# A change to a kernel

A Trainium2 kernel in raw Bass. Each change is traced through the code before it is run; then its result is given, and at the end why.

## The inputs

From the reference program:

~~~python
D_MODEL = 1024
BATCH = 1
SEQ = 256
DEPTH = 2
HEAD_DIM = 64
HEADS_A = 8
VDIM_A = 2 * HEAD_DIM
WIDTH_A = HEADS_A * VDIM_A
DILATED_GROUPS = ((128, 1), (512, 4), (2048, 16))
N_GROUPS_B = 3
HEADS_PER_GROUP_B = 4
HEADS_B = N_GROUPS_B * HEADS_PER_GROUP_B
WIDTH_B = HEADS_PER_GROUP_B * HEAD_DIM
D_FF = 4 * D_MODEL
ROPE_THETA = 500000.0
ROT_FRACTION = 4
Q_BLOCK = 128
EPS = 1e-6
NEG_INF = -1e30
Q_A_COLS = HEADS_A * 2 * HEAD_DIM
K_A_COLS = HEADS_A * 2 * HEAD_DIM
V_A_COLS = HEADS_A * VDIM_A
QKV_B_COLS = HEADS_B * HEAD_DIM
GATE_COLS = 2 * D_MODEL
IN_COLS = Q_A_COLS + K_A_COLS + V_A_COLS + 3 * QKV_B_COLS + GATE_COLS
IN_SPLITS = (
    Q_A_COLS,
    Q_A_COLS + K_A_COLS,
    Q_A_COLS + K_A_COLS + V_A_COLS,
    Q_A_COLS + K_A_COLS + V_A_COLS + QKV_B_COLS,
    Q_A_COLS + K_A_COLS + V_A_COLS + 2 * QKV_B_COLS,
    Q_A_COLS + K_A_COLS + V_A_COLS + 3 * QKV_B_COLS,
)
DEPTH_2 = 1
CTX_LEN = 256
GRID_W = 64
HY_WIDTH = 512
HY_BANDS = 16
def setup_inputs(seed=0):
    out = dict(first_inputs(seed))
    for name, value in second_inputs(seed + 1).items():
        if name != "x":
            out[name + "_2"] = value
    return out
def setup_inputs(seed=0):
    import zlib
    import numpy as np
    out = dict(_drawn_inputs(seed))
    spreads = {}
    factors = {'norm_mix_g': 6.361,
     'qk_gain_a': 8.0,
     'lambda_a': 5.119,
     'subln_g_a': 4.854,
     'qk_gain_b': 8.0,
     'gate_bias': 8.0,
     'norm2_post_2': 4.232,
     'hy_conv_b_2': 33.172,
     'hy_ffn_b1_2': 24.168,
     'hy_ffn_b2_2': 30.2,
     'hy_freq_2': 64.0,
     'rw_w_up_2': 2.823,
     'rw_ln_g_2': 50.43,
     'rw_ln_b_2': 200.0,
     'norm1_pre_2': 3.863,
     'norm1_post_2': 6.365,
     'hy_ffn_w1_2': 8.0,
     'hy_ffn_w2_2': 8.0,
     'hy_ffn_w3_2': 8.0,
     'rw_a0_2': 4.477,
     'rw_r_k_2': 2.817,
     'rw_k_k_2': 3.422}
    for name, (base, spread) in spreads.items():
        noise = np.random.default_rng([zlib.crc32(name.encode()), seed]).standard_normal(out[name].shape)
        drawn = base * np.exp(spread * noise) if base else spread * noise
        out[name] = jnp.asarray(drawn.astype(out[name].dtype))
    for name, factor in factors.items():
        out[name] = (out[name] * factor).astype(out[name].dtype)
    return out
~~~

## The kernel

This version passes the check below. Parts that the changes do not touch are left out, as marked.

~~~python
from contextlib import ExitStack
import numpy as np
import concourse.bass as bass
from concourse import mybir
F32 = mybir.dt.float32
I32 = mybir.dt.int32
ALU = mybir.AluOpType
ACT = mybir.ActivationFunctionType
AX = mybir.AxisListType
P = 128
D = 1024
KT = D // P
SEQ = 256
# ... lines 14 to 44 left out
def vector_columns():
# ... lines 46 to 54 left out
    for name, n in (("c", 8), ("c_lat", 8), ("c_ctx", 8), ("mod_b", 48), ("norm1_pre", 8), ("norm1_post", 8),
# ... lines 56 to 58 left out
                    ("inv_freq", 1), ("keep_row0", 1), ("only_row0", 1), ("ones", 1), ("rot_sign", 1), ("not_row0", 1), ("eps", 1), ("rw_eps", 1), ("stack", 32)):
# ... lines 60 to 155 left out
def weight_chunks():
# ... lines 157 to 199 left out
    cols("wo2", "w_out_2", 0, 0, D)
# ... lines 201 to 359 left out
class Jobs:
    def __init__(self):
        self.order, self.at, self.count, self.last_job_of_chunk = [], {}, {"v": 0, "s": 0}, {}
        self.row, self.before = {}, []
        add = self.add
        for tt in range(TT):
            for q in range(2):
                add(("xT", tt, q), "v")
# ... lines 368 to 452 left out
        self.before = now
# ... lines 454 to 472 left out
    def second_block(self):
# ... lines 474 to 534 left out
        for i in range(4):
            add(("wo2", i), "v", [("wo2", 0, i // 2)] if i % 2 else [])
        add(("norm", "post1", 0), "s")
        add(("norm", "moe", 0), "s")
# ... lines 539 to 582 left out
NORMS = [("mix", 0), ("mlp", 0), ("mix", 1), ("mlp", 1), ("ctx", 0), ("lat", 0), ("moe", 0)]
A_QK, A_VA, A_VB, A_GATES, A_OA, A_OB, A_WORK = 0, 7168, 9216, 10752, 14848, 16896, 17920
# ... lines 585 to 597 left out
def build(nc, t, out):
# ... lines 599 to 619 left out
    with ExitStack() as ctx:
        def sb(name, shape, dt=F32):
            return ctx.enter_context(nc.sbuf_tensor(name, shape, dt))
        def sem(name):
            return ctx.enter_context(nc.semaphore(name))
        ring = sb("ring", [P, SLOTS * SLOT])
        arena = sb("arena", [P, ARENA])
        xT = sb("xT", [P, KT, SEQ])
        hT = sb("hT", [P, 2, KT, SEQ])
# ... lines 629 to 634 left out
        amp = sb("amp", [P, 6, KT])
        lamv = sb("lamv", [P, 8])
        gains = sb("gains", [P, 8])
        stat = sb("stat", [P, 64])
# ... lines 639 to 653 left out
        eps = col("eps")
# ... lines 655 to 665 left out
        def mod_target(name, nl, c, n):
            to, bias = (mods[nl % 2], ("ada_b", nl)) if name == "ada" else (mod, "mod_b")
            return to[:, 4 * c:4 * c + 4, 0:n], wide(cols_of(bias)[:, 4 * c:4 * c + 4], n)
        def cond(i):
            return hT[:, 1, i].rearrange("p (a b) -> p a b", b=32)
        def wide(v, n):
            return v.unsqueeze(2).to_broadcast([v.shape[0], v.shape[1], n])
        def rep(v, n):
            return v.unsqueeze(1).to_broadcast([v.shape[0], n, v.shape[1]])
        slot_loaded = [sem(f"slot_loaded{i}") for i in range(EXPERT_SLOTS + OTHER_SLOTS)]
        bank_full = sem("bank_full")
        freed = {"v": sem("freed_vector"), "s": sem("freed_scalar")}
        vectors_loaded, const_loaded = sem("vectors_loaded"), sem("const_loaded")
        small_loaded, late_loaded = sem("small_loaded"), sem("late_loaded")
        x_loaded = sem("x_loaded")
        vector_chain, scalar_chain, pool_chain = sem("vector_chain"), sem("scalar_chain"), sem("pool_chain")
        angles_ready = sem("angles_ready")
        rope_ready = sem("rope_ready")
        cond_ready = sem("cond_ready")
        lam_sums = sem("lam_sums")
        lam_exp = sem("lam_exp")
        squares_ready = sem("squares_ready")
        scaled_ready = sem("scaled_ready")
        h_ready = sem("h_ready")
        qk_squared = sem("qk_squared")
        qk_normed = sem("qk_normed")
        qk_swapped = sem("qk_swapped")
        qk_turned = sem("qk_turned")
        qk_roped = sem("qk_roped")
        rowmax_a, weights_a = sem("rowmax_a"), sem("weights_a")
        oa_squared, oa_ready = sem("oa_squared"), sem("oa_ready")
        rowmax_b, exp_b, weights_b = sem("rowmax_b"), sem("exp_b"), sem("weights_b")
# ... lines 698 to 703 stand in the diff
        pads_zeroed, conv_done = sem("pads_zeroed"), sem("conv_done")
        filter_angle, filter_sin, abs_ready = sem("filter_angle"), sem("filter_sin"), sem("abs_ready")
        z_ready, product_ready, hyena_done = sem("z_ready"), sem("product_ready"), sem("hyena_done")
        lora_mixed, value_mixed, tanh_ready = sem("lora_mixed"), sem("value_mixed"), sem("tanh_ready")
        kk_raw, kk_squared, kk_ready = sem("kk_raw"), sem("kk_squared"), sem("kk_ready")
        kk_inverted = sem("kk_inverted")
        decay_sums, decay_exp, prep_done = sem("decay_sums"), sem("decay_exp"), sem("prep_done")
        first_operands = sem("first_operands")
        masks_ready = sem("masks_ready")
        inverse_begun, state_scaled, state_done = sem("inverse_begun"), sem("state_scaled"), sem("state_done")
        solve_loaded, unit_added, blocks_solved = sem("solve_loaded"), sem("unit_added"), sem("blocks_solved")
        bonus_in, y_done, y_squared, gate_in, yrw_ready = (sem("bonus_in"), sem("y_done"), sem("y_squared"),
                                                           sem("gate_in"), sem("yrw_ready"))
        x_mid = sem("x_mid")
        wo2_squared, mid_squared = sem("wo2_squared"), sem("mid_squared")
        logits_ready, aff_ready, slots_ready = sem("logits_ready"), sem("aff_ready"), sem("slots_ready")
        diag_ready, chosen, gate_spread, silu_ready = sem("diag_ready"), sem("chosen"), sem("gate_spread"), sem("silu_ready")
        xc_ready = sem("xc_ready")
        out_squared, out_summed, out_root, x_final = sem("out_squared"), sem("out_summed"), sem("out_root"), sem("x_final")
        def filled(eng, key, turns=0):
            n = jobs.at[key][0]
            eng.wait_ge(bank_full, n + 1 + turns * EXPERT_JOBS)
            return bank[n % BANKS]
        def emptied(eng, key, turns=0):
            _, e, k = jobs.at[key]
            eng.wait_ge(freed[e], k + 1 + turns * EXPERT_EMPTIED[e])
        class Emptier:
            def __init__(self, e):
                self.e, self.n = e, 0
            def __call__(self, ins, key):
                assert jobs.at[key][1:] == (self.e, self.n), (key, jobs.at[key], self.n)
                ins.then_inc(freed[self.e], 1)
# ... lines 736 to 751 left out
        def slot_space(n, width):
# ... lines 753 to 761 left out
            if k == state_slot:
                return hT[:, :].rearrange("p a b c -> p (a b c)")
# ... lines 764 to 810 left out
        spare = hT[:, 1].rearrange("p a b -> p (a b)")
# ... lines 812 to 819 left out
        def end_decay(g, cc):
            return stat[:, 34 + 8 * (g % 2):42 + 8 * (g % 2)].rearrange("p (a b) -> p a b", b=2)[:, :, cc]
# ... lines 822 to 829 left out
        def second_pool(pool, chain):
# ... lines 831 to 879 left out
            nc.gpsimd.tensor_tensor(ar(E_DIAG, KT, P), rep(ident, KT), wide(amp[:, 4, :], P), ALU.mult).then_inc(diag_ready, 1)
        def second_scalar(act, chain, free, norm, shifted):
            sc = nc.scalar
            def copy(key, out_, width=512, shape=None):
# ... lines 884 to 886 left out
                free(sc.activation(out_, b, ACT.Identity), key)
            def spectrum(m):
                copy(("fH", m), ar(B_HF + 512 * m, 512))
            norm("lat", 0, xT, lambda k: mod[:, k, 0:1], hT[:, 0], lambda: spectrum(0))
# ... lines 891 to 897 left out
            def raw(i):
                b = filled(act, ("rw", i))
                last = sc.activation(raw_tile(i)[:, 1:SEQ + 1], b[:, 0:SEQ], ACT.Identity)
                if 4 <= i < 13:
                    last = sc.activation(ar(R_RAWC, 9, PADW)[:, i - 4, 1:SEQ + 1], b[:, SEQ:512], ACT.Identity)
# ... lines 903 to 914 left out
            def gates(i):
                b = filled(act, ("gates2", i))
                free(sc.activation(ar(E_GATES + 512 * i, 512), b[:, :], ACT.Sigmoid), ("gates2", i))
            act.wait_ge(lora_mixed, 1)
            for s in SEQS:
                lw = ar(mixed_tile(s, "lora"), SEQ, parts=slice(0, 64))
                sc.activation(lw, lw, ACT.Tanh).then_inc(tanh_ready, 1)
            for what, g, *at in rwkv_steps():
# ... lines 923 to 926 left out
                elif what == "ksq":
                    act.wait_ge(kk_raw, g + 1)
                    filled(act, ("S", 0, 1) if g else ("iy", 3))
                    sc.activation(ar(R_SQ, 1024), ar(R_KK, 1024), ACT.Square).then_inc(kk_squared, 1)
# ... lines 931 to 934 left out
                elif what == "kk":
                    b = filled(act, ("kk", g))
                    free(sc.activation(ar(R_ROOT, SEQ), b[:, 0:SEQ], ACT.Sqrt), ("kk", g))
                elif what == "lora":
# ... lines 939 to 941 left out
                    for hf in range(2):
                        for half, to, bias in (("lw", R_LD, "w0"), ("la", R_A, "a0")):
                            b = filled(act, (half, g, hf))
                            for i in range(2):
                                ct = 2 * hf + i
                                last = sc.activation(ar(to + SEQ * ct, SEQ), b[:, SEQ * i:SEQ * i + SEQ], ACT.Sigmoid,
                                                     bias=col(bias, 4 * d + ct))
                            free(last, (half, g, hf))
                elif what == "exp":
# ... lines 951 to 958 left out
                    sc.activation(ar(operand(g, "AT"), 1024), at_in[0], ACT.Exp, scale=at_in[1])
                    sc.activation(ar(operand(g, "BT" if g == 1 else "KT"), 1024), bt_in[0], ACT.Exp, scale=bt_in[1])
                    if s == "lat":
                        sc.activation(ar(operand(g, "RT"), 1024), rt_in[0], ACT.Exp, scale=rt_in[1])
                    sc.activation(stat[:, 34 + 8 * d:42 + 8 * d], stat[:, 0:8], ACT.Exp).then_inc(decay_exp, 1)
                elif what == "BK":
                    for i, half in enumerate(("bT", "kT")):
                        copy((half, g, *at), turned_operands(at[0])[:, i], shape=P)
                elif what == "U0":
                    for par in range(2):
                        copy((what, g, *at, par), first_u[:, par], 256, 64)
                elif what == "U":
                    b = filled(act, (what, g, *at))
                    free(sc.activation(ar(R_U, 512), b[:, :], ACT.Identity), (what, g, *at))
                elif what == "T":
                    copy((what, g, *at), x_of(at[1]), shape=P)
                elif what == "XT":
                    copy((what, g, *at), xt_of(g, at[1]), shape=P)
                elif what == "pick":
                    copy((what, g), picked, P)
                elif what == "W6":
                    d = g % 2
                    rows = slice(64, 128) if d == 0 else slice(0, 64)
                    b = filled(act, (what, g, *at))
                    for par in range(2):
                        last = sc.activation(w_of(2 * at[0] + par)[rows, :, 0:64],
                                             b[rows, 256 * par:256 * par + 256].rearrange("p (a b) -> p a b", b=64), ACT.Identity)
                    free(last, (what, g, *at))
            lg = ar(mixed_tile("lat", "lg"), SEQ)
            sc.activation(lg, lg, ACT.Sigmoid).then_inc(gate_in, 1)
            act.wait_ge(y_done, 1)
            sc.activation(ar(R_SQ, 1024), ar(R_Y, 1024), ACT.Square).then_inc(y_squared, 1)
            gates(4)
            for hf in range(2):
                b = filled(act, ("gvar", hf))
# ... lines 994 to 1012 stand in the diff
                act.wait_ge(logits_ready, tt + 1)
                free(sc.activation(ar(E_AFF + N_EXP * tt, N_EXP), b[:, 0:N_EXP], ACT.Exp, bias=stat[:, tt:tt + 1],
                                   accum_out=stat[:, 2 + tt:3 + tt]), ("router", tt))
            for tt in range(TT):
                for q in range(2):
                    copy(("h2", tt, q), ar(E_H2, TT, D)[:, tt, 512 * q:512 * q + 512])
            sc.activation(stat[:, 62:63], eps, ACT.Silu)
            def expert(k0, more, done):
                for q in range(4):
                    b = filled(act, ("up1", k0, q), more)
                    done(sc.activation(raw_row(2 * q), b[:, :], ACT.Identity), ("up1", k0, q))
                    if q >= 1:
                        gate(k0, q - 1, more)
                    if q == 1:
                        for tt in range(TT):
                            b = filled(act, ("sl", k0, tt), more)
                            done(sc.activation(ar(E_SELT + P * tt, P), b[:, 0:P], ACT.Identity), ("sl", k0, tt))
                    if k0 == N_EXP - 1:
                        for half in range(2):
                            if q < 2:
                                copy(("xtok", q, half), ar(E_XTOK, TT, D)[:, q, 512 * half:512 * half + 512])
                            elif q == 2:
                                copy(("gain", half), ar(E_GAIN + 512 * half, 512))
                    if k0 == 1:
                        for j in GATHERED_AFTER[q]:
                            copy(("xe", j), ar(E_XE, KT, 512)[:, j])
                gate(k0, 3, more)
                if k0 == N_EXP - 1:
                    sc.activation(stat[:, 62:63], eps, ACT.Sqrt)
                down(k0, 1, more, done)
                if k0 == N_EXP - 1:
                    for q in range(3):
                        for tt in range(TT):
                            square_of_out(q, tt)
                down(k0, 3, more, done)
            def down(k0, q, more, done):
                b = filled(act, ("dn", k0, q), more)
                done(sc.activation(down_row(q), b[:, 0:256], ACT.Identity), ("dn", k0, q))
            def gate(k0, q, more):
                b = filled(act, ("eu", k0, q), more)
                sc.activation(ar(E_SL + 128 * q, 128), b[:, 0:128], ACT.Silu).then_inc(silu_ready, 1)
            def square_of_out(q, tt):
                emptied(act, ("cb", N_EXP - 1, q, tt if q >= 2 else None))
                return sc.activation(ar(E_SQ + 256 * (4 * tt + q), 256), ar(E_ACC, TT, D)[:, tt, 256 * q:256 * q + 256], ACT.Square,
                                     accum_out=stat[:, 16 + 4 * tt + q:17 + 4 * tt + q])
            for half in range(2):
                key = ("xc", 0, half)
                b = filled(act, key)[:, 0:2 * P].rearrange("p (a b) -> p a b", b=2 * CAP)
                sc.activation(ar(E_XC, KT, CAP)[:, 4 * half:4 * half + 4], b[:, :, 0:CAP], ACT.Identity)
                free(sc.activation(ar(E_XC1, KT, CAP)[:, 4 * half:4 * half + 4], b[:, :, CAP:2 * CAP], ACT.Identity), key)
            for k0 in range(FIRST_LOOPED):
                expert(k0, 0, free)
            with act.Fori(FIRST_LOOPED, N_EXP - 1) as e:
                expert(FIRST_LOOPED, e - FIRST_LOOPED, free.looped)
            free.skip(N_EXP - 1 - FIRST_LOOPED)
            expert(N_EXP - 1, 0, free)
            for tt in range(TT):
                square_of_out(3, tt).then_inc(out_squared, 1)
# ... lines 1071 to 1077 stand in the diff
            norm("lat", 0, xT, lambda k: amp[:, 0, k:k + 1], hT[:, 0])
            u = ar(B_U, HY_T, SEQ)
            for i in range(6):
                emptied(dve, ("hy", i))
                raw = hyena_raw(i)
                for j in range(2):
                    k = 2 * i + j
                    last = v.tensor_scalar(u[:, k], raw[:, j, 1:SEQ + 1], col("conv_w1", k), col("conv_b", k), ALU.mult, ALU.add)
                chain(last)
                for name, lo in (("conv_w0", 0), ("conv_w2", 2)):
                    for j in range(2):
                        k = 2 * i + j
                        last = v.scalar_tensor_tensor(out=u[:, k], in0=raw[:, j, lo:lo + SEQ], scalar=col(name, k), in1=u[:, k],
                                                      op0=ALU.mult, op1=ALU.add)
                    chain(last)
                dve.sem_inc(conv_done, 1)
            z = ar(B_Z, CT, SEQ)
            v.tensor_tensor(z, z, u[:, 4:8], ALU.mult).then_inc(z_ready, 1)
            emptied(dve, ("mod", 0, 8))
            chain(v.scalar_tensor_tensor(out=amp[:, 2, :], in0=mod[:, 32:40, 0], scalar=1.0, in1=cols_of("norm2_pre"),
                                         op0=ALU.add, op1=ALU.mult))
            for i, g, s in ((3, "norm1_post", 16), (4, "norm2_post", 40)):
                chain(v.tensor_tensor(amp[:, i, :], mod[:, s:s + 8, 0], cols_of(g), ALU.mult))
            keep = stat[:, 16:30]
            chain(v.tensor_tensor(keep, cols_of("mu0"), cols_of("mu1"), ALU.add))
            chain(v.tensor_scalar(keep, keep, -1.0, 1.0, ALU.mult, ALU.add))
            chain(v.tensor_scalar(stat[:, 30:34], cols_of("k_a"), -1.0, 1.0, ALU.mult, ALU.add))
            def mix(s, tiles):
                pairs = []
                for i in tiles:
                    if s == "lat":
                        pairs.append((raw_tile(i), ar(R_ZL, RW_T, SEQ)[:, i], i))
# ... lines 1110 to 1142 left out
            for ct in range(CT):
                b = filled(dve, ("iy", ct))
                free(v.tensor_scalar(y[:, ct], b[:, 0:SEQ], stat[:, 60 + ct:61 + ct], None, ALU.mult), ("iy", ct))
# ... lines 1146 to 1155 left out
            for what, g, *at in rwkv_steps():
# ... lines 1157 to 1169 left out
                elif what == "kinv":
# ... lines 1171 to 1173 left out
                    v.reciprocal(inv, inv).then_inc(kk_inverted, 1)
# ... lines 1175 to 1187 left out
                elif what == "centre":
                    chain(v.tensor_scalar(stat[:, 0:8], rows(c_, P)[:, :, P - 1], 0.5, None, ALU.mult))
                    chain(v.tensor_tensor(rows(c_, P), rows(c_, P), wide(stat[:, 0:8], P), ALU.subtract))
# ... lines 1191 to 1199 left out
                elif what == "mul":
                    bt, kt_, rt = (ar(operand(g, x), 1024) for x in ("BT", "KT", "RT"))
                    km = ar(R_C, CT, SEQ)
                    for ct in range(CT):
                        last = v.tensor_scalar(km[:, ct], ar(R_A, CT, SEQ)[:, ct], col("k_a", ct), stat[:, 30 + ct:31 + ct],
# ... lines 1205 to 1308 left out
                                            in1=v_[:, 2 * hf:2 * hf + 2], op0=ALU.mult, op1=ALU.mult), ("bonus", hf))
            y = ar(R_Y, CT, SEQ)
            for hf in range(2):
                b = filled(dve, ("gmean", hf))
                free(v.tensor_tensor(y[:, 2 * hf:2 * hf + 2], y[:, 2 * hf:2 * hf + 2], rows(b[:, :]), ALU.subtract), ("gmean", hf))
            emptied(dve, ("gmean", 1))
            dve.sem_inc(y_done, 1)
            emptied(dve, ("gvar", 1))
            chain(v.reciprocal(ar(R_ROOT, 1024), ar(R_ROOT, 1024)))
            chain(v.tensor_tensor(ar(R_Y, 1024), ar(R_Y, 1024), ar(R_ROOT, 1024), ALU.mult))
            for ct in range(CT):
                last = v.tensor_scalar(y[:, ct], y[:, ct], col("ln_g", ct), col("ln_b", ct), ALU.mult, ALU.add)
            chain(last)
            chain(v.tensor_tensor(y, y, kms, ALU.add))
            for hf in range(2):
                b = filled(dve, ("gup", hf))
                free(v.tensor_tensor(ar(R_YOUT, CT, SEQ)[:, 2 * hf:2 * hf + 2], y[:, 2 * hf:2 * hf + 2], rows(b[:, :]), ALU.mult),
                     ("gup", hf))
                emptied(dve, ("gup", hf))
                dve.sem_inc(yrw_ready, 1)
            emptied(dve, ("gates2", 7))
            for j in range(8):
                b = filled(dve, ("branch2", j))
                if j >= 2:
                    dve.wait_ge(mix_ready, 8 * DEPTH + j - 1)
                g = ar(E_G + 512 * (j % 2), 2, SEQ)
                v.tensor_tensor(g[:, 0], b[:, 0:SEQ], ar(E_GATES + SEQ * j, SEQ), ALU.mult)
                free(v.tensor_tensor(g[:, 1], b[:, SEQ:512], ar(E_GATES + SEQ * (8 + j), SEQ), ALU.mult), ("branch2", j))
                emptied(dve, ("branch2", j))
                dve.sem_inc(gated, 1)
            m = ar(E_MX, KT, SEQ)
            for i in range(4):
# ... lines 1341 to 1354 stand in the diff
                v.tensor_reduce(stat[:, tt:tt + 1], b[:, 0:N_EXP], AX.X, ALU.max, negate=True).then_inc(logits_ready, 1)
            emptied(dve, ("router", 1))
            chain(v.reciprocal(stat[:, 4:6], stat[:, 2:4]))
            v.tensor_tensor(aff, aff, wide(stat[:, 4:6], N_EXP), ALU.mult).then_inc(aff_ready, 1)
            low = slice(0, N_EXP)
            def line(n, w=SEQ):
                return ar(E_TOP + SEQ * n, w, parts=low)
            a, left, above, equal, nth, taken, order = ar(E_AFT, SEQ, parts=low), line(0), line(1), line(2), line(3), line(4), line(5)
            tops, passed, place = line(6, 32), ar(E_TOP + SEQ * 6 + 32, 3, parts=low), ar(E_TOP + SEQ * 6 + 64, 3, 8, parts=low)
            bound, more_above, need = (ar(E_TOP + SEQ * 6 + 96 + n, 1, parts=low) for n in range(3))
            slots = ar(E_SLOTS, CAP)
            b = filled(dve, ("affT", 0))
            free(v.tensor_copy(a, b[low, 0:SEQ]), ("affT", 0))
            emptied(dve, ("affT", 0))
            for r in range(4):
                chain(v.max(out=tops[:, 8 * r:8 * r + 8], in_=left if r else a))
                if r < 3:
                    least = tops[:, 8 * r + 7:8 * r + 8]
                    v.tensor_scalar(line(7 + r), a, least, 0.0, ALU.is_ge, ALU.add, accum_out=passed[:, r:r + 1])
                    chain(v.scalar_tensor_tensor(out=left, in0=left if r else a, scalar=least, in1=left if r else a,
                                                 op0=ALU.is_lt, op1=ALU.mult))
            dve.wait_ge(router_loaded, 32)
            chain(v.tensor_tensor(place, rep(slots[low, 0:8], 3), wide(passed, 8), ALU.add))
            chain(v.tensor_scalar(place, place, float(CAP), 4.0, ALU.is_gt, ALU.mult))
            late = tops[:, 8:32].rearrange("p (a b) -> p a b", b=8)
            chain(v.tensor_tensor(late, late, place, ALU.add))
            chain(v.tensor_reduce(bound, tops, AX.X, ALU.min))
            v.tensor_scalar(above, a, bound, 0.0, ALU.is_gt, ALU.add, accum_out=more_above)
            chain(v.tensor_scalar(equal, a, bound, None, ALU.is_equal))
            chain(v.tensor_scalar(need, more_above, -1.0, float(CAP), ALU.mult, ALU.add))
            ones = col("ones")[low].to_broadcast([N_EXP, SEQ])
            chain(v.tensor_tensor_scan(out=nth, data0=ones, data1=equal, initial=0.0, op0=ALU.mult, op1=ALU.add))
# ... lines 1387 to 1450 left out
            for tt in range(TT):
                dve.wait_ge(out_squared, tt + 1)
                v.tensor_reduce(stat[:, 24 + tt:25 + tt], stat[:, 16 + 4 * tt:20 + 4 * tt], AX.X, ALU.add).then_inc(out_summed, 1)
            for tt in range(TT):
                dve.wait_ge(out_root, tt + 1)
                chain(v.reciprocal(stat[:, 28 + tt:29 + tt], stat[:, 26 + tt:27 + tt]))
                for half in range(2):
                    o = ar(E_U, TT, D)[:, tt, 512 * half:512 * half + 512]
                    v.scalar_tensor_tensor(out=o, in0=o, scalar=stat[:, 28 + tt:29 + tt],
                                           in1=ar(E_XTOK, TT, D)[:, tt, 512 * half:512 * half + 512],
                                           op0=ALU.mult, op1=ALU.add).then_inc(x_final, 1)
        def second_tensor(pe, start, finish, chunk, product, four_sums, turn, columns, norm, normed, keep_busy, done):
# ... lines 1463 to 1465 left out
            def raw(i):
# ... lines 1467 to 1469 left out
                pairs = [(w[:, k, (i % 4) * P:(i % 4 + 1) * P], hT[:, :, k, :] if both else hT[:, 0, k]) for k in range(KT)]
# ... lines 1471 to 1479 left out
            for i in range(6):
                w = chunk(("hy", 0, i // 2))
                columns(("hy", i), w, (2 * (i % 2), 2 * (i % 2) + 1), h_of if i == 0 else lambda k: hT[:, 0, k], KT)
# ... lines 1483 to 1515 left out
            def gates(i):
                w = chunk(("gates2", 0, i // 2))
                columns(("gates2", i), w, (2 * (i % 2), 2 * (i % 2) + 1), lambda k: hT[:, 0, k], KT)
# ... lines 1519 to 1756 left out
            for i in range(4):
                w = chunk(("wo2", 0, i // 2))
                b = start(("wo2", i))
                if i == 2:
                    mean_bank = start(("norm", "post1", 0), 2)
# ... lines 1762 to 1773 left out
            b = start(("norm", "moe", 0))
# ... lines 1775 to 1781 left out
            for k in range(KT):
                h = normed("moe", 0)(k)
# ... lines 1784 to 1792 left out
            for tt in range(TT):
                for q in range(2):
                    tokens("h2", hT[:, 0], tt, q)
# ... lines 1796 to 1815 left out
            def expert(k0, e, more):
# ... lines 1817 to 1849 left out
                for q in range(4):
# ... lines 1851 to 1868 left out
                    if k0 == N_EXP - 1 and q < 2:
                        for half in range(2):
                            tokens("xtok", xT, q, half)
# ... lines 1872 to 1901 left out
        def _(sp):
# ... lines 1903 to 1914 left out
            for n, (key, *_rest) in enumerate(chunks):
# ... lines 1916 to 1926 left out
                elif slot_of(n) == early_slot:
                    sp.wait_ge(x_mid, 4)
# ... lines 1929 to 1966 left out
        def _(act):
            chain = Chain(act, scalar_chain)
            free = Emptier("s")
            def norm(tag, l, src, shift, target, after_squares=None):
                if (tag, l) in WHOLE_SQUARES:
                    for half in range(2):
                        sq = ar(work_of(tag), KT, SEQ)[:, 4 * half:4 * half + 4]
                        nc.scalar.activation(sq, src[:, 4 * half:4 * half + 4], ACT.Square).then_inc(squares_ready, 1)
                if after_squares:
                    after_squares()
                b = filled(act, ("norm", tag, l))
                free(nc.scalar.activation(ar(work_of(tag) + 2048, SEQ), b[:, 0:SEQ], ACT.Sqrt, bias=eps), ("norm", tag, l))
                if shift is not None:
                    shifted(tag, l, shift, target)
            def square_of_pair(tag, i):
                pair = slice(2 * i, 2 * i + 2)
                nc.scalar.activation(ar(work_of(tag), KT, SEQ)[:, pair], xT[:, pair], ACT.Square).then_inc(squares_ready, 1)
            def shifted(tag, l, shift, target):
                for k in range(KT):
                    act.wait_ge(scaled_ready, SCALED_BEFORE[norm_number(tag, l)] + k + 1)
                    nc.scalar.activation(target[:, k], target[:, k], ACT.Identity, bias=shift(k)).then_inc(h_ready, 1)
# ... lines 1988 to 1991 left out
            def context(what, n):
                if what == "norm":
                    emptied(act, ("cT", 1, 1))
                    norm("ctx", 0, ar(B_CT, KT, SEQ), lambda k: mod[:, k, 1:2], hT[:, 1])
# ... lines 1996 to 2008 left out
            nc.scalar.activation(amp[:, 5, :], cols_of("c_lat"), ACT.Silu).then_inc(cond_ready, 1)
            emptied(act, ("xT", 1, 1))
            norm("mix", 0, xT, None, None)
# ... lines 2012 to 2014 left out
            def rope_and_lambdas():
                act.wait_ge(angles_ready, 1)
                nc.scalar.activation(rope[:, 1, :], ar(0, SEQ), ACT.Sin, scale=col("rot_sign")).then_inc(rope_ready, 1)
# ... lines 2018 to 2020 left out
                nc.scalar.activation(lamv[:, 0:2 * DEPTH], lamv[:, 4:4 + 2 * DEPTH], ACT.Exp).then_inc(lam_exp, 1)
            for l in range(DEPTH):
                shift_mix = lambda k: mods[l % 2][:, k, 0:1]
                if l:
                    norm("mix", l, xT, shift_mix, hT[:, 0])
                else:
                    emptied(act, ("ada", 0, ADA_ORDER[-1]))
                    shifted("mix", 0, shift_mix, hT[:, 0])
                    rope_and_lambdas()
                modulations(side_modulations(l, MIX_NORM))
                def root(i):
# ... lines 2032 to 2034 left out
                    free(nc.scalar.activation(ar(A_WORK + 1024 + 512 * (i % 2), 512), b[:, :], ACT.Sqrt, bias=eps),
# ... lines 2036 to 2057 left out
                def root_of_oa(p2):
# ... lines 2059 to 2061 left out
                    free(nc.scalar.activation(root_oa, b[:, :], ACT.Sqrt, bias=eps), ("on", l, p2))
                for h in range(HEADS_A + 2):
                    if h >= 4 and h % 2 == 0:
                        square_of_oa(h // 2 - 2)
                    if h < HEADS_A:
                        for c in range(2):
                            act.wait_ge(rowmax_a, 16 * l + 2 * h + c + 1)
                            b = filled(act, ("sA", l, h, c))
                            for qt in range(TT):
                                s = 16 * (h % 2) + 4 * c + qt
                                last = nc.scalar.activation(
                                    ar(A_WORK + 1024 * (h % 2) + 512 * c + SEQ * qt, SEQ), b[:, SEQ * qt:SEQ * qt + SEQ],
                                    ACT.Exp, bias=stat[:, s:s + 1], accum_out=stat[:, s + 2:s + 3])
                            free(last, ("sA", l, h, c))
                        b = filled(act, ("gates", l, h))
                        for j in range(2):
                            last = nc.scalar.activation(ar(A_GATES + SEQ * (2 * h + j), SEQ), b[:, SEQ * j:SEQ * j + SEQ],
                                                        ACT.Sigmoid, bias=col(("gate_bias", l), 2 * h + j))
# ... lines 2080 to 2086 left out
                for turn in range(4 + 1):
# ... lines 2088 to 2090 left out
                    if turn < 4:
                        for u in heads_of_turn(turn):
                            act.wait_ge(rowmax_b, 8 * l + u + 1)
                            s = score_b(u)
                            nc.scalar.activation(s, s, ACT.Exp, bias=stat[:, 32 + u % 4:33 + u % 4],
                                                 accum_out=stat[:, 36 + u % 4:37 + u % 4]).then_inc(exp_b, 1)
# ... lines 2097 to 2106 left out
                norm("mlp", l, xT, lambda k: mods[l % 2][:, 24 + k, 0:1], hT[:, 0])
# ... lines 2108 to 2118 left out
        def _(dve):
# ... lines 2120 to 2129 left out
            def norm(tag, l, src, amp_of, target):
                n = norm_number(tag, l)
                rs = ar(work_of(tag) + 2048, SEQ)
                emptied(dve, ("norm", tag, l))
                chain(v.reciprocal(rs, rs))
                if target is None:
                    return rs
                scaled(src, amp_of, rs, target)
            def scaled(src, amp_of, rs, target):
                for k in range(KT):
                    v.scalar_tensor_tensor(out=target[:, k], in0=src[:, k], scalar=amp_of(k), in1=rs,
                                           op0=ALU.mult, op1=ALU.mult).then_inc(scaled_ready, 1)
            before = []
            def modulations(now):
                for name, l, c in before:
                    key = (name, l, c)
                    n = 1 if name == "ada" else 2
                    to, bias = mod_target(name, l, c, n)
                    b = filled(dve, key)
                    free(v.tensor_tensor(to, b[:, 0:4 * n].rearrange("p (a b) -> p a b", b=n), bias, ALU.add), key)
                before[:] = now
            def sums(l, now, row_of):
                for key in now:
# ... lines 2153 to 2157 left out
                    of = (lambda k: cond(0)[:, k, 0:1]) if l == 0 else (lambda k: amp[:, 5, k:k + 1])
# ... lines 2159 to 2168 left out
            def biases(now):
                for key in now:
                    to, bias = mod_target(*key, 1)
                    b = filled(dve, key)
                    free(v.tensor_tensor(to, b[:, 0:4].rearrange("p (a b) -> p a b", b=1), bias, ALU.add), key)
            def context(what, n):
# ... lines 2175 to 2179 left out
                elif what == "norm":
                    emptied(dve, ("mod", 0, 11))
                    for i, w in ((0, 0), (1, 1)):
                        chain(v.scalar_tensor_tensor(out=amp[:, i, :], in0=mod[:, 8:16, w], scalar=1.0, in1=cols_of("norm1_pre"),
                                                     op0=ALU.add, op1=ALU.mult))
                    norm("ctx", 0, ar(B_CT, KT, SEQ), lambda k: amp[:, 1, k:k + 1], hT[:, 1])
# ... lines 2186 to 2200 left out
                elif what == "fsum":
                    b = filled(dve, ("fsum", 0))
                    free(v.reciprocal(stat[:, 60:64], b[:, 0:4]), ("fsum", 0))
            dve.wait_ge(vectors_loaded, 16)
            for tt in range(TT):
                for q in range(2):
                    b = filled(dve, ("xT", tt, q))
                    free(v.tensor_copy(xT[:, 4 * q:4 * q + 4, tt * P:tt * P + P],
                                       b[:, :].rearrange("p (a b) -> p a b", b=P)), ("xT", tt, q))
            rs = norm("mix", 0, None, None, None)
# ... lines 2211 to 2236 left out
            for l in range(DEPTH):
                def amplitude(i, g, s, last_chunk):
                    emptied(dve, ("ada", l, last_chunk))
                    chain(v.scalar_tensor_tensor(out=amp[:, i, :], in0=mods[l % 2][:, s:s + 8, 0], scalar=1.0,
                                                 in1=cols_of((g, l)), op0=ALU.add, op1=ALU.mult))
                amplitude(0, "norm_mix_g", 8, 3)
                amp_mix = lambda k: amp[:, 0, k:k + 1]
                if l:
                    norm("mix", l, xT, amp_mix, hT[:, 0])
                else:
                    scaled(xT, amp_mix, rs, hT[:, 0])
# ... lines 2248 to 2253 left out
                for i in range(14 + 3):
# ... lines 2255 to 2259 left out
                    if 1 <= i <= 14:
# ... lines 2261 to 2263 left out
                        rs = ar(A_WORK + 1024 + 512 * (j % 2), 512)
                        chain(v.reciprocal(rs, rs))
                        g = 0 if j < 4 else 1 if j < 8 else 2 if j < 11 else 3
                        free(v.scalar_tensor_tensor(out=ar(A_QK + 512 * j, 512), in0=b[:, :], scalar=gains[:, g:g + 1],
                                                    in1=rs,
# ... lines 2269 to 2281 left out
                def weights_of_head(h):
                    emptied(dve, ("sA", l, h, 1))
                    s, r = 16 * (h % 2), 40 + 4 * (h % 2)
                    v.reciprocal(stat[:, r:r + 2], stat[:, s + 2:s + 4])
                    chain(v.reciprocal(stat[:, r + 2:r + 4], stat[:, s + 6:s + 8]))
                    chain(v.tensor_scalar(stat[:, r + 2:r + 4], stat[:, r + 2:r + 4], gains[:, 4 + l:5 + l], None, ALU.mult))
                    p = ar(A_WORK + 1024 * (h % 2), 2, TT, SEQ)
                    for qt in range(TT):
# ... lines 2290 to 2292 left out
                        chain(v.tensor_scalar(w, p[:, 0, qt], stat[:, r + qt:r + qt + 1], None, ALU.mult))
                        v.scalar_tensor_tensor(out=w, in0=p[:, 1, qt], scalar=stat[:, r + 2 + qt:r + 3 + qt], in1=w,
                                               op0=ALU.mult, op1=ALU.add).then_inc(weights_a, 1)
                chain(v.tensor_scalar(gains[:, 6:7], col(("subln_g", l)), 1.0 - LAM_INIT[l], None, ALU.mult))
                def norm_of_oa(p2):
                    emptied(dve, ("on", l, p2))
                    o = ar(A_OA + 512 * p2, 512)
                    chain(v.reciprocal(root_oa, root_oa))
                    v.scalar_tensor_tensor(out=o, in0=o, scalar=gains[:, 6:7], in1=root_oa,
                                           op0=ALU.mult, op1=ALU.mult).then_inc(oa_ready, 1)
                for h in range(HEADS_A + 2):
                    if h < HEADS_A:
                        for c in range(2):
                            b = filled(dve, ("sA", l, h, c))
                            s = 16 * (h % 2) + 4 * c
                            v.tensor_reduce(stat[:, s:s + 2], b[:, :].rearrange("p (a b) -> p a b", b=SEQ), AX.X, ALU.max,
# ... lines 2309 to 2319 left out
                for turn in range(4 + 1):
                    if turn < 4:
# ... lines 2322 to 2329 left out
                        for u in heads_of_turn(turn):
                            emptied(dve, ("sB", l, u, 1))
                            v.tensor_reduce(stat[:, 32 + u % 4:33 + u % 4], score_b(u), AX.X, ALU.max, negate=True).then_inc(rowmax_b, 1)
                    if turn >= 1:
# ... lines 2334 to 2336 left out
                        chain(v.reciprocal(stat[:, 48 + at:50 + at], stat[:, 36 + at:38 + at]))
                        for u in earlier:
                            v.tensor_scalar(score_b(u), score_b(u), stat[:, 48 + u % 4:49 + u % 4], None, ALU.mult).then_inc(weights_b, 1)
# ... lines 2340 to 2353 left out
                emptied(dve, ("branchA", l, 7))
                for j in range(8):
                    b = filled(dve, ("branchB", l, j))
                    if j >= 4:
                        dve.wait_ge(mix_ready, 8 * l + j - 3)
                    free(v.tensor_tensor(ar(A_WORK + SEQ * (j % 4), SEQ), b[:, 0:SEQ], ar(A_GATES + SEQ * (8 + j), SEQ), ALU.mult),
                         ("branchB", l, j))
                    emptied(dve, ("branchB", l, j))
                    dve.sem_inc(gated, 1)
                for i in range(4):
                    b = filled(dve, ("wo", l, i))
                    for j in (2 * i, 2 * i + 1):
                        last = v.scalar_tensor_tensor(out=xT[:, j], in0=b[:, SEQ * (j % 2):SEQ * (j % 2) + SEQ],
                                                      scalar=mods[l % 2][:, 16 + j, 0:1], in1=xT[:, j], op0=ALU.mult, op1=ALU.add)
                    free(last, ("wo", l, i))
                amplitude(1, "norm_mlp_g", 32, 11)
                norm("mlp", l, xT, lambda k: amp[:, 1, k:k + 1], hT[:, 0])
                modulations(side_modulations(l, MLP_NORM))
                for i in range(16):
                    mlp_sums(l, "up", i)
                    b = filled(dve, ("up", l, i))
                    dve.wait_ge(relu_ready, 16 * l + i + 1)
                    r = ar(A_QK + 512 * i, 512)
                    free(v.tensor_tensor(r, r, b[:, :], ALU.mult), ("up", l, i))
                    biases(mlp_modulations(l, "up", i))
                    if i == 0:
                        modulations([])
                    for step in context_steps(l, i):
                        context(*step)
                for j in range(8):
                    mlp_sums(l, "down", j)
                    b = filled(dve, ("down", l, j))
# ... lines 2386 to 2392 stand in the diff
            def start(key, ahead=0):
                n = done[0] + ahead
                assert jobs.order[n] == key, (n, jobs.order[n], key)
                if n >= BANKS:
                    emptied(pe, jobs.order[n - BANKS])
                return bank[n % BANKS]
            def finish(mm):
                mm.then_inc(bank_full, 1)
                done[0] += 1
            def chunk(key):
                n = chunk_at[key]
                pe.wait_ge(slot_loaded[slot_of(n)], 16 * loads(n))
                return slot_view(key)
            def product(out_, pairs):
                for i, (a, b) in enumerate(pairs):
                    mm = nc.tensor.matmul(out_, a, b, start=(i == 0), stop=(i == len(pairs) - 1))
                return mm
            def four_sums(out_, pairs, start=True, stop=True):
                for i, (a, b) in enumerate(pairs):
                    o = out_[32 * (i % 4):32 * (i % 4) + 32]
                    mm = nc.tensor.matmul(o, a, b, start=(start and i < 4), stop=(stop and i >= len(pairs) - 4))
                return mm
            def turn(out_, in_):
                return nc.tensor.transpose(out_, in_, ident[0:in_.shape[0], 0:in_.shape[0]])
            def keep_busy(b, n):
                for _ in range(n):
                    nc.tensor.matmul(b[:, :], ident, cst[:, 0:512], start=True, stop=True)
            def columns(key, w, tiles, rhs, count):
                b = start(key)
                for i, j in enumerate(tiles):
                    for k in range(count):
                        mm = nc.tensor.matmul(b[:, i * SEQ:(i + 1) * SEQ], w[:, k, j * P:(j + 1) * P], rhs(k),
# ... lines 2425 to 2436 left out
            def norm(tag, l):
                finish(mean_of_squares(tag, l, range(KT) if (tag, l) in WHOLE_SQUARES else range(6, KT)))
# ... lines 2439 to 2501 left out
            for tt in range(TT):
                for q in range(2):
                    b = start(("xT", tt, q))
# ... lines 2505 to 2513 left out
            def normed(tag, l):
                n = norm_number(tag, l)
                def rhs(k):
                    pe.wait_ge(h_ready, H_BEFORE[n] + k + 1)
                    return hT[:, 0, k]
                return rhs
            for l in range(DEPTH):
# ... lines 2521 to 2524 left out
                def values(name, c, tt):
                    w = chunk((name, l, c))
                    b = start((name, l, c, tt))
                    finish(product(b[:, 0:w.shape[2]], [(hT[:, 0, k, tt * P:(tt + 1) * P], w[:, k, :]) for k in range(KT)]))
                def values_a(c, tt):
                    values("va", c, tt)
                for i in range(14 + 3):
# ... lines 2532 to 2534 left out
                    if i < 14:
# ... lines 2536 to 2539 left out
                        columns(("qk", l, i), w, (2 * (i % 2), 2 * (i % 2) + 1), h_of if i == 0 else lambda k: hT[:, 0, k], KT)
# ... lines 2541 to 2557 left out
                for h in range(HEADS_A + 2):
                    if h < HEADS_A:
# ... lines 2560 to 2569 left out
                        columns(("gates", l, h), w, (2 * (h % 2), 2 * (h % 2) + 1), lambda k: hT[:, 0, k], KT)
# ... lines 2571 to 2671 left out
                for i in range(16):
                    w = chunk(("up", l, i // 2))
                    columns(("up", l, i), w, (2 * (i % 2), 2 * (i % 2) + 1), h_of if i == 0 else lambda k: hT[:, 0, k], KT)
# ... lines 2675 to 2691 left out
def work_of(tag):
    return {"ctx": B_WORK, "lat": B_STAGE, "moe": E_WORK}.get(tag, A_WORK)
def host_arrays(i):
# ... lines 2695 to 2734 left out
    put("eps", np.full(P, EPS, np.float32))
# ... lines 2736 to 2764 left out
~~~

## The check

Each version is built for the chip and then run in the instruction-level simulator with its race detector on. The run must end, and the outputs must be finite and agree with the reference within bounds. A version can fail by a data race, a semaphore race, a deadlock, NaN or inf, wrong values, a read of memory that it has not written, or a refusal by the build. The simulator fills memory that was never written with NaN and refuses most reads of bytes that still belong to an earlier tile. The race detector takes semaphore waits and drains, with what follows from them, as order. Queue order serves between TensorE's matmuls and transposes, except in the row-tile case below; on another engine it does not order a compute instruction's write after an earlier compute instruction's read, whatever the distance. It also counts as data races, when nothing orders them, two engines on one PSUM bank and 32-partition quadrant, reads included; two matmuls from different row tiles of one tiling mode into one bank and quadrant; and two Pool instructions in which different Q7 cores both read or both write the same 16 partitions, the cores being counted from each operand's start partition. A wait on an engine's compute instruction covers its earlier compute instructions. Most reads of SBUF or PSUM bytes last written under another tensor's name are refused, padding included.

## Change 1, to the kernel above

~~~diff
--- before.py
+++ after.py
@@ -698,6 +698,7 @@
         relu_ready = sem("relu_ready")
         mod_summed = sem("mod_summed")
         gated, mix_ready = sem("gated"), sem("mix_ready")
+        inverted = sem("inverted")
         stored = sem("stored")
         ctx_loaded, filter_loaded, fourier_loaded = sem("ctx_loaded"), sem("filter_loaded"), sem("fourier_loaded")
         lora_loaded, router_loaded = sem("lora_loaded"), sem("router_loaded")
@@ -994,19 +995,21 @@
                 free(sc.activation(ar(R_ROOT + 512 * hf, 512), b[:, :], ACT.Sqrt, bias=col("rw_eps")), ("gvar", hf))
             for i in range(5, 8):
                 gates(i)
-            sc.activation(stat[:, 62:63], eps, ACT.Sqrt)
+            sc.activation(stat[:, 62:63], eps, ACT.Ln)
+            def inverse_root(tag):
+                b = filled(act, ("norm", tag, 0))
+                free(sc.activation(rs, b[:, 0:SEQ], ACT.Ln, bias=eps), ("norm", tag, 0))
+                emptied(act, ("norm", tag, 0))
+                sc.activation(rs, rs, ACT.Exp, scale=-0.5).then_inc(inverted, 1)
             for i in range(4):
                 b = filled(act, ("wo2", i))
                 sc.activation(ar(E_WORK + 512 * i, 512), b[:, :], ACT.Square).then_inc(wo2_squared, 1)
             rs = ar(E_WORK + 2048, SEQ)
-            b = filled(act, ("norm", "post1", 0))
-            free(sc.activation(rs, b[:, 0:SEQ], ACT.Sqrt, bias=eps), ("norm", "post1", 0))
+            inverse_root("post1")
             for i in range(4):
                 act.wait_ge(x_mid, i + 1)
                 sc.activation(ar(E_WORK, KT, SEQ)[:, 2 * i:2 * i + 2], xT[:, 2 * i:2 * i + 2], ACT.Square).then_inc(mid_squared, 1)
-            b = filled(act, ("norm", "moe", 0))
-            free(sc.activation(rs, b[:, 0:SEQ], ACT.Sqrt, bias=eps), ("norm", "moe", 0))
-            sc.activation(stat[:, 62:63], eps, ACT.Exp)
+            inverse_root("moe")
             shifted("moe", 0, lambda k: mod[:, 24 + k, 0:1], hT[:, 0])
             for tt in range(TT):
                 b = filled(act, ("router", tt))
@@ -1071,7 +1074,7 @@
             for tt in range(TT):
                 act.wait_ge(out_summed, tt + 1)
                 sc.activation(stat[:, 26 + tt:27 + tt], stat[:, 24 + tt:25 + tt], ACT.Sqrt, bias=eps, scale=1.0 / D).then_inc(out_root, 1)
-        def second_vector(dve, chain, free, norm):
+        def second_vector(dve, chain, free, norm, scaled):
             v = nc.vector
             def rows(view, n=SEQ):
                 return view.rearrange("p (a b) -> p a b", b=n)
@@ -1341,14 +1344,14 @@
                 b = filled(dve, ("wo2", i))
                 dve.wait_ge(wo2_squared, i + 1)
                 free(v.tensor_tensor(m[:, 2 * i:2 * i + 2], rows(b[:, :]), wide(amp[:, 3, 2 * i:2 * i + 2], SEQ), ALU.mult), ("wo2", i))
-            emptied(dve, ("norm", "post1", 0))
             rs = ar(E_WORK + 2048, SEQ)
-            chain(v.reciprocal(rs, rs))
+            dve.wait_ge(inverted, 1)
             for i in range(4):
                 pair = slice(2 * i, 2 * i + 2)
                 chain(v.tensor_tensor(m[:, pair], m[:, pair], rep(rs, 2), ALU.mult))
                 v.tensor_tensor(xT[:, pair], xT[:, pair], m[:, pair], ALU.add).then_inc(x_mid, 1)
-            norm("moe", 0, xT, lambda k: amp[:, 2, k:k + 1], hT[:, 0])
+            dve.wait_ge(inverted, 2)
+            scaled(xT, lambda k: amp[:, 2, k:k + 1], rs, hT[:, 0])
             aff = ar(E_AFF, TT, N_EXP)
             for tt in range(TT):
                 b = filled(dve, ("router", tt))
@@ -2386,7 +2389,7 @@
                     free(v.scalar_tensor_tensor(out=xT[:, j], in0=b[:, 0:SEQ], scalar=mods[l % 2][:, 40 + j, 0:1], in1=xT[:, j],
                                                 op0=ALU.mult, op1=ALU.add), ("down", l, j))
                     biases(mlp_modulations(l, "down", j))
-            second_vector(dve, chain, free, norm)
+            second_vector(dve, chain, free, norm, scaled)
         @block.tensor
         def _(pe):
             done = [0]
~~~

### Trace

1. The diff, hunk by hunk.
- Semaphores: a new `inverted`.
- `second_scalar`: the dummy activation into `stat[:,62:63]` changes from Sqrt to Ln. A new `inverse_root(tag)` does Ln from the norm bank into `rs` (`E_WORK+2048`, 256 fp32), waits on `emptied`, then does Exp with scale -0.5 in place and increments `inverted`. It replaces the Sqrt for `post1` and `moe`. The dummy Exp is removed.
- `second_vector` takes `scaled`.
- Vector side, post1: `emptied(norm post1)` and `chain(v.reciprocal(rs, rs))` become `dve.wait_ge(inverted, 1)`.
- Vector side, moe: `norm("moe", ...)` becomes a wait for `inverted` 2 plus `scaled(...)`.
- The call passes `scaled`.

2. Names and signatures. `inverse_root` uses `rs`, which is assigned later in `second_scalar`. It is a closure variable, and the first call `inverse_root("post1")` stands after `rs = ar(E_WORK + 2048, SEQ)`. `scaled(src, amp_of, rs, target)` is called with four arguments in that order, and the definition and the call of `second_vector` both gain the fifth parameter. No name error appears.

3. Emptier count. Does Scalar still release each norm bank once, in job order? `free(sc.activation(rs, ..., ACT.Ln, bias=eps), ("norm", tag, 0))` is one call per key, as before. The Exp adds only to `inverted`. `freed["s"]` keeps its counts, so `jobs.at[key][1:]` still matches.

4. Scalar read after write inside `inverse_root`. Ln writes `rs`, Exp reads it. `emptied(act, ("norm", tag, 0))` waits for `freed["s"] >= k+1`, and the Ln itself raises it to k+1. Only Scalar increments it, so the wait is met by the Ln and cannot hang. The line closes the dependence.

5. Reuse of `rs` between the norms. Scalar's moe Ln overwrites `rs`, which Vector read in four multiplies. The last multiply is chained, and the following xT add carries `x_mid` 4. Scalar waits `x_mid, i + 1` up to 4 before the last square and then the Ln. Exp of post1 is also before that, through `inverted` 1 to Vector and back through `x_mid`. Closed by `act.wait_ge(x_mid, i + 1)`.

6. Semaphore `inverted`. Increments: Exp post1 gives 1, Exp moe gives 2, both from Scalar. The second cannot occur before Vector has passed its wait for 1, because it needs `x_mid` 4. No ambiguous wait.

7. Values. Ln(mean + eps) times -0.5 through Exp gives (mean + eps)^-1/2, the same quantity as sqrt followed by reciprocal. The bank holds a mean, and `bias=eps` is added before the function, as before. Both functions are Scalar functions with SBUF fp32 output, and the Ln has PSUM input. The Trainium skill's page on ScalarE activation LUTs lists a set holding exp and ln, and says that table loads are placed by the back end. The dummy write to `stat[:,62:63]` keeps its position, and the following Silu dummy comes after several waits. The difference is likely within the bounds of the check.

8. The waits removed with the moe norm on Vector. Before, `emptied` and a chained reciprocal stood between the last xT add and `scaled`. Now only `inverted` 2 stands there. Does it order the Vector write of xT pair 3 before the Vector read in `scaled`? That add increments `x_mid` to 4; Scalar waits for 4, squares and increments `mid_squared`; the norm bank is filled from those squares; Ln and Exp follow and give `inverted` 2. In fact Scalar's own wait for `x_mid` 4 already precedes its Exp. So all four adds are complete when Vector passes the wait. `scaled_ready` still gets eight increments.

9. The waits removed with post1 on Vector. The loop before it is, for i = 0..3:
`free(v.tensor_tensor(m[:, 2 * i:2 * i + 2], rows(b[:, :]), wide(amp...)), ("wo2", i))`.
Trip 0 writes `m[:, 0:2]`, trip 1 `m[:, 2:4]`, trip 2 `m[:, 4:6]`, trip 3 `m[:, 6:8]`. Each adds 1 to `freed["v"]`, and none is chained. The next Vector access of `m` was formerly after `chain(v.reciprocal(rs, rs))`. A wait on that instruction covered all four writes.

10. What orders them now? Vector waits `inverted` 1 and then issues `chain(v.tensor_tensor(m[:, pair], m[:, pair], rep(rs, 2), ALU.mult))` with pair 0:2. This reads and overwrites what trip 0 wrote. `inverted` 1 comes from Scalar: Exp after Ln after `filled(norm post1)`. Scalar's input for it is `wo2_squared`, raised by squares that read the wo2 banks, not `m`. On the Scalar side nothing waits for `freed["v"]` of a wo2 job: Scalar squares bank i before Vector is even allowed to read it (`dve.wait_ge(wo2_squared, i + 1)`).

11. Could TensorE carry the order? `start` waits only for job n - BANKS. The order is wo2 0..3, then norm post1, so post1 would wait for wo2 0 only with BANKS at 4 or fewer. PSUM has eight banks of 2 KiB; the constant's line is not printed. `mean_bank = start(("norm", "post1", 0), 2)` is even taken at i = 2. The TensorE lines after that are left out, but the mean needs the squares in `E_WORK`, not `m`. No printed line joins trip 0's write to `inverted` 1.

12. Does the queue help? Vector writes three more instructions after trip 0, each with waits in between that concern Scalar's squares or TensorE's fills. None of these waits is for a Vector completion. The skill's VectorE page states that the DRAIN does not make a same-engine read after write safe, though it measured that one intervening op removes the stale read on silicon. Between Vector's compute instructions the check counts only semaphore waits and drains as order, so distance in the queue gives none. The write of `m[:, 0:2]` by the wo2 0 multiply and the read and rewrite by the first `rs` multiply are unordered.

13. Extent. The first multiply is chained, and its completion covers wo2 1..3, so pairs 1 to 3 are ordered. Only pair 0 is exposed, as both a read after write and a write after write. Values in the simulator would probably still be right.

14. Weighing. The Scalar half, the reuse of `rs`, the moe half and the counts all hold. The removed chained reciprocal was also the completion fence for `m`, and `inverted` 1 does not replace it. The forecast is a data race on `m[:, 0:2]` in `E_MX`, between two Vector instructions. What remains open is an unseen TensorE wait for wo2 0, or a detector lenient on a read several instructions later.

Verdict before the run: it fails with a data race (chance of passing: 14 in 100).

### Result

The version failed with a data race.

~~~text
RaceCondition: Single-core race (core 0)
READ(arena) without proper synchronization with prior op WRITE(arena) which is DVE instruction #1312, but this READ is only synchronized with DVE instructions through #1311.
Prior Instruction I-4923 : DVE TensorTensor wait:S[wo2_squared]>=1 out=[dt.float32@arena_set+7424:[[25344, 128], [1, 512]]] in=[dt.float32@bank2_set:[[512, 128], [1, 512]], dt.float32@amp_set+24:[[48, 128], [1, 2], [0, 256]]] op=AluOpType.mult  update:S[freed_vector]++1
Current Instruction I-4934 : DVE TensorTensor wait:S[inverted]>=1 out=[dt.float32@arena_set+7424:[[25344, 128], [1, 512]]] in=[dt.float32@arena_set+7424:[[25344, 128], [1, 512]], dt.float32@arena_set+11520:[[25344, 128], [0, 2], [1, 256]]] op=AluOpType.mult  update:S[vector_chain]++1
~~~

## Trying a fix

Step 12 found it: I-4923, DVE #1312, writes `m[:, 0:2]` at arena+7424 under `wo2_squared` 1, and I-4934 reads it under `inverted` 1, synchronized only through #1311. A Vector completion wait must return; `("wo2", 3)` covers all four writes.

~~~diff
--- before.py
+++ after.py
@@ -1346,4 +1346,5 @@
                 free(v.tensor_tensor(m[:, 2 * i:2 * i + 2], rows(b[:, :]), wide(amp[:, 3, 2 * i:2 * i + 2], SEQ), ALU.mult), ("wo2", i))
             rs = ar(E_WORK + 2048, SEQ)
+            emptied(dve, ("wo2", 3))
             dve.wait_ge(inverted, 1)
             for i in range(4):
~~~

The fourth wo2 multiply raises `freed["v"]` to the count waited for, so the wait cannot hang and covers the writes of all four pairs before `m` is touched. No increment or job count changes. The moe half is already ordered by `x_mid` 4 and `inverted` 2. What remains is a fault hidden behind this one, or the rounding of Ln and Exp moving an expert's choice of tokens; both look unlikely. Chance of passing: 90 in 100.

The patched version passed the check.

The run confirms that the wait for `("wo2", 3)` closes the fault and that the moe half needs no line of its own; the patched version was not run on a chip. The patch cures the fault and keeps the whole change. By step 13, a wait for `("wo2", 0)` in the same place would be the narrower mend; no run tested it.

## Why change 1 failed

A semaphore orders only what its increment follows, and by the check Vector's queue order does not replace a completion wait for a read after a write. Before the change, the wait in `chain(v.reciprocal(rs, rs))` covered the earlier unwaited writes of `m` as well as its own result. Count 1 of the new semaphore follows Scalar's Exp and what led to it, and none of that follows the wo2 0 multiply.

On a chip (not run) harm is unlikely. The Trainium skill's VectorE page says the DRAIN does not make a same-engine read-after-write safe, but measured that one intervening Vector op removes the stale read. Here the wo2 multiplies 1 to 3 intervene.

The trace in hindsight. The forecast was right, and by the real cause. Steps 9 and 10 decided it.

Step 10 is false in "Scalar's input for it is `wo2_squared`". Scalar raises `wo2_squared` and Vector waits on it; the Ln waits on `bank_full` through `filled(act, ("norm", tag, 0))`. The conclusion stands.

Step 11 leaned on the unprinted `BANKS` and on left-out TensorE lines. The message settles that doubt: no unseen wait covers wo2 0. Step 13's narrowing to pair 0 fits the reported pair; the message does not name the write-after-write part separately. Step 8, which found the moe half ordered, is borne out by the patched version, which passed with no further wait there.

To carry over. When an instruction with a completion wait is removed or moved to another engine, list the earlier reads and writes that its wait also covered and that conflict with a later access. Check that the new semaphore, or another wait, orders each of them, and not only the moved result.
